# A change to a kernel

A Trainium2 kernel in raw Bass. Each change is traced through the code before it is run; then its result is given, and at the end why.

## The inputs

From the reference program:

~~~python
D_MODEL = 1024
BATCH = 1
SEQ = 128
DEPTH = 2
DEC_BATCH = 1
DEC_SEQ = 512
PAST_LEN = 256
GRID_W = 64
GLA_HEADS = 4
GLA_DV = D_MODEL // 8
GLA_DK = GLA_DV // 2
GLA_RANK = 16
GLA_TAU = 16.0
GLA_CHUNK = 32
GMLP_CHUNK = 128
GMLP_CH = 128
GMLP_GROUPS = (D_MODEL // 2) // GMLP_CH
ATTN_HEADS = 8
ATTN_KV_HEADS = 2
ATTN_HEAD_DIM = 64
ATTN_GROUP = ATTN_HEADS // ATTN_KV_HEADS
WINDOW = 128
ATTN_BLOCK = 128
ROPE_BASE = 10000.0
BRANCH_W = D_MODEL // 2
N_BRANCH = 3
N_GROUPS = 4
EXPERTS_PER_GROUP = 4
N_EXPERTS = N_GROUPS * EXPERTS_PER_GROUP
TOP_K_IN_GROUP = 2
EXPERT_FF = D_MODEL // 4
LN_EPS = 1e-5
IN_WIDTHS = (GLA_HEADS * GLA_DK, GLA_HEADS * GLA_DK, GLA_HEADS * GLA_DV, GLA_HEADS * GLA_DV,
             GLA_RANK, GLA_RANK, 2 * GMLP_GROUPS * GMLP_CH,
             ATTN_HEADS * ATTN_HEAD_DIM, ATTN_KV_HEADS * ATTN_HEAD_DIM, ATTN_KV_HEADS * ATTN_HEAD_DIM,
             N_BRANCH * D_MODEL)
IN_COLS = sum(IN_WIDTHS)
F32 = jnp.float32
~~~

The reference program's inputs, by name, type and shape:

~~~text
x_prompt: float32 [1, 128, 1024]
x_sample: float32 [1, 512, 1024]
state_gla: float32 [1, 2, 2, 4, 64, 128]
cache_k: float32 [1, 2, 256, 2, 64]
cache_v: float32 [1, 2, 256, 2, 64]
c: float32 [1, 1024]
c_ctx: float32 [1024]
ada_w: float32 [2, 1024, 6144]
ada_b: float32 [2, 6144]
w_in: float32 [2, 1024, 6432]
gla_gate_w: float32 [2, 2, 16, 256]
gla_gate_b: float32 [2, 2, 256]
gla_norm_g: float32 [2, 512]
gmlp_ln_g: float32 [2, 512]
gmlp_ln_b: float32 [2, 512]
gmlp_ws: float32 [2, 4, 128, 128]
gmlp_bs: float32 [2, 4, 128]
attn_sink: float32 [2, 8]
w_branch: float32 [2, 3, 512, 1024]
w_out: float32 [2, 1024, 1024]
ln1_g: float32 [2, 1024]
ln1_b: float32 [2, 1024]
ln2_g: float32 [2, 1024]
ln2_b: float32 [2, 1024]
router_group_w: float32 [2, 1024, 4]
router_group_b: float32 [2, 4]
router_expert_w: float32 [2, 1024, 16]
router_expert_b: float32 [2, 16]
expert_w_gate: float32 [2, 16, 1024, 256]
expert_w_up: float32 [2, 16, 1024, 256]
expert_w_down: float32 [2, 16, 256, 1024]
~~~

## The kernel

This version passes the check below. Parts that the changes do not touch are left out, as marked.

~~~python
from contextlib import ExitStack
import numpy as np
import concourse.bass as bass
from concourse import mybir
F32, I32 = mybir.dt.float32, mybir.dt.int32
ALU, ACT, AXL = mybir.AluOpType, mybir.ActivationFunctionType, mybir.AxisListType
P = 128
D = 1024
KD = D // P
DEPTH = 2
T = 5
TOK = T * P
HALF = TOK // 2
CTX = 256
GRID_W = 64
GLA_H, DK, DV, RANK = 4, 64, 128, 16
PAIRS = GLA_H // 2
GLA_TAU = 16.0
HEADS, KV_HEADS, HD = 8, 2, 64
EPS = 1e-5
ALPHA = (2.0 * DEPTH) ** 0.25
NG, EG = 4, 4
NE = NG * EG
FF = D // 4
LOGITS = NG + NE
N_MIXER = 9
TILES = 26
BIG = 1e30
C_AQ, C_AK, C_AV, C_AG, C_LR, C_U, C_V, C_CQ, C_CK, C_MG = 0, 256, 512, 1024, 1536, 1568, 2080, 2592, 3104, 3360
V_ADA, V_NORM, V_GB, V_ROWS = 0, 48, 52, 56
UNITS = T * HEADS
MOD_FIRST, MOD_ALL = 8, 24
RING = 6
BLK = 2048
def head_beside(i):
    return i // 2 if i % 2 == 0 and i < 2 * GLA_H else None
def mod_beside(i):
    b = MOD_FIRST + (i - 5) // 2
    return b if i >= 5 and i % 2 and b < MOD_ALL else 0
def build_tables():
    jobs, blocks = [], []
    def job(eng, *key):
        jobs.append((key, eng))
    def block(name, last):
        blocks.append((name, last))
    job("D", "vec")
    for b in range(MOD_FIRST):
        job("D", "mod", b)
        block(("ada", b), ("mod", b))
    job("D", "modT")
    for k in range(KD):
# ... lines 52 to 100 left out
    for i in range(UNITS + 3):
        h = head_beside(i)
        if h is not None:
            job("A", "ms", h)
        if i < UNITS:
            job("A", "s", i)
        if 2 <= i < UNITS + 2:
            job("A", "pT", i - 2)
        if i >= 4 and i % 2 == 0:
            job("D", "pv", (i - 4) // 2)
        b = mod_beside(i)
        if b:
            job("D", "mod", b)
            block(("ada", b), ("mod", b))
    for half in range(2):
        for n in range(3):
            for q in range(4):
                job("A", "gate", half, n, q)
                job("D", "proj", half, n, q)
            block(("wb", half, n), ("proj", half, n, 3))
            block(("mg", half, n, 0), ("gate", half, n, 1))
            block(("mg", half, n, 1), ("gate", half, n, 3))
    for t in range(T + 2):
        for cb in range(4 if t < T else 0):
            job("D", "y", t, cb)
        if t >= 2:
            job("A", "h2T", t - 2)
    for cb in range(4):
        block(("wout", cb), ("y", T - 1, cb))
    job("D", "logit")
    job("D", "rank")
# ... lines 132 to 150 left out
        number[key] = n
        moved[key] = (eng, count[eng])
    assert len(blocks) % RING == 0
    return jobs, number, moved, blocks, moe_block
JOBS, NUMBER, MOVED, BLOCKS, MOE_BLOCK = build_tables()
BLOCK_NO = {name: n for n, (name, _) in enumerate(BLOCKS)}
PER_TILE = 4
CONST, _at = {}, 0
for _name, _width in (("ident", P), ("ones", P), ("before", P), ("gla_mask", 2 * P), ("att_mask", 2 * P), ("swap", P),
                      ("cos", 4 * P), ("sin", 4 * P), ("run", TOK), ("eps", 1), ("over", 5), ("first", 4),
                      ("tile", TILES)):
    CONST[_name] = (_at, _width)
    _at += _width
CONST_W = _at
def const_tile():
    c = np.zeros((P, CONST_W), np.float32)
    r, q = np.arange(P)[:, None], np.arange(P)[None, :]
    def put(name, values):
        at, width = CONST[name]
        c[:, at:at + width] = values
    put("ident", r == q)
    put("ones", 1.0)
    put("before", r < q)
    put("gla_mask", np.concatenate([r <= q, r >= q], 1))
# ... lines 175 to 177 left out
    for base in range(0, P, 2 * quarter):
        for i in range(quarter):
            swap[base + quarter + i, base + i] = -1.0
            swap[base + i, base + quarter + i] = 1.0
    put("swap", swap)
    freq = np.power(np.float32(10000.0), -np.arange(quarter, dtype=np.float32) / np.float32(quarter)).astype(np.float32)
    tok = np.arange(4 * P)
    row, col = (tok // GRID_W).astype(np.float32), (tok % GRID_W).astype(np.float32)
    ang = np.stack([(row if d % HD < HD // 2 else col) * freq[d % quarter] for d in range(P)]).astype(np.float32)
    put("cos", np.cos(ang))
    put("sin", np.sin(ang))
    put("run", np.broadcast_to((np.arange(TOK) % P != 0), (P, TOK)))
    put("eps", EPS)
    put("over", P * np.arange(5.0)[None, :])
    put("first", np.arange(4.0, 0.0, -1.0)[None, :])
    put("tile", np.arange(float(TILES))[None, :])
    return c
_INS = ["x_prompt", "x_sample", "state_gla", "cache_k", "cache_v", "c", "c_ctx", "ada_w", "ada_b", "w_in",
        "gla_gate_w", "gla_gate_b", "gla_norm_g", "gmlp_ln_g", "gmlp_ln_b", "gmlp_ws", "gmlp_bs", "attn_sink",
        "w_branch", "w_out", "ln1_g", "ln1_b", "ln2_g", "ln2_b", "router_group_w", "router_group_b",
        "router_expert_w", "router_expert_b", "expert_w_gate", "expert_w_up", "expert_w_down"]
_OUTS = [("y", (TOK, D)), ("new_state", (DEPTH, 2, GLA_H, DK, DV)), ("new_k", (DEPTH, P, P)), ("new_v", (DEPTH, P, P))]
def build_program(nc, A):
    with ExitStack() as ctx:
        def sb(name, width, dt=F32, parts=P):
            return ctx.enter_context(nc.sbuf_tensor(name, [parts, width], dt))
        per_layer = []
        def sem(name):
            per_layer.append(ctx.enter_context(nc.semaphore(name)))
            return per_layer[-1]
# ... lines 208 to 211 left out
        mg = sb("mg", KD * TOK)
        xr = sb("xr", T * D)
        ar = sb("ar", 11904)
        vst = sb("vst", P)
        vec = sb("vec", 72)
        mod = sb("mod", 32)
        cs = sb("cs", 16)
# ... lines 219 to 228 left out
        zero = sb("zero", D // 2)
        def cst(name, parts=P):
            at, width = CONST[name]
            return const[0:parts, at:at + width]
        ident = cst("ident")
        eps = cst("eps")
# ... lines 235 to 255 left out
        kvt = ar[:, 5760:7040].rearrange("p (t c) -> p t c", t=T)
        kT = ar[:, 7040:8320].rearrange("p (g t) -> p g t", g=KV_HEADS)
        kcT = ar[:, 8320:8832].rearrange("p (g t) -> p g t", g=KV_HEADS)
        ckn = ar[:, 8832:9088].rearrange("p (a c) -> p a c", a=2)
        cvn = ar[:, 9088:9344].rearrange("p (a c) -> p a c", a=2)
        lr = ar[:, 9344:9984]
        sq = [ar[:, 9984 + 640 * i:10624 + 640 * i] for i in range(2)]
        wsn = ar[:, 9984:10496].rearrange("p (g s) -> p g s", g=4)
        spare = ar[:, 11264:11392]
        s0 = ar[:, 11392:11904].rearrange("p (c v) -> p c v", c=4)
        sig = sq
        gtmp = lr
        bcA = ar[:, 0:4096].rearrange("p (v d) -> p v d", v=4)
        bcB = ar[:, 4096:8192].rearrange("p (v d) -> p v d", v=4)
        ytmp = ar[:, 8192:8448]
        R = {}
        at = 8448
        for name, width in (("lg", T * LOGITS), ("ge", 20), ("G", 20), ("gx", 20), ("gm", 5), ("gs", 5), ("gp", 5),
                            ("es", 20), ("e2", 20), ("E1", 20), ("E2", 20), ("m1", 5), ("m2", 5), ("dq", 5),
                            ("w1", 5), ("w2", 5), ("big", 80), ("M1", 80), ("M2", 80), ("M", 80), ("rk", 96),
                            ("cmp", 80), ("nt", 16), ("end", 16), ("base", 16), ("pos", 10), ("ex", TILES + 1),
                            ("exc", TILES * NE), ("pairs", TILES // 2)):
            R[name] = ar[:, at:at + width]
            at += width
        posi = ctx.enter_context(nc.sbuf_tensor("posi", [P, 10], I32))
        exi = ctx.enter_context(nc.sbuf_tensor("exi", [P, TILES + 1], I32))
# ... lines 282 to 288 left out
        silu, hid = mg[:, 4096:4352], mg[:, 4352:4608]
        hidT = [mg[:, 4608 + 256 * i:4864 + 256 * i].rearrange("p (f s) -> p f s", f=2) for i in range(2)]
        PS = ctx.enter_context(nc.psum_tensor("PS", [P, 4, 1024], F32))
        x_in = A["x"]
        y_out = A["y"]
        mod_rows = A["mod_rows"]
        rows = A["rows"]
        ident_in, const_in, x_in_sem, x_copied, w2_zero, zeroed, zero_set = (
            ctx.enter_context(nc.semaphore(n)) for n in ("ident_in", "const_in", "x_in", "x_copied", "w2_zero", "zeroed", "zero_set"))
        filled, act_moved, dve_moved = sem("filled"), sem("act_moved"), sem("dve_moved")
        landed = [sem(f"landed{i}") for i in range(RING)]
        vectors_in, gates_in, mixer_in, router_in = (sem(n) for n in ("vectors_in", "gates_in", "mixer_in", "router_in"))
        act_step, dve_step = sem("act_step"), sem("dve_step")
        cond_ready = sem("cond_ready")
        abs_done, softplus, decay_ready, exp_ready, qk_ready = (
            sem(n) for n in ("abs_done", "softplus", "decay_ready", "exp_ready", "qk_ready"))
        var_ready, std_ready, vn_ready = sem("var_ready"), sem("std_ready"), sem("vn_ready")
        rope_ready, states_in, square_ready, bra_ready = (
            sem(n) for n in ("rope_ready", "states_in", "square_ready", "bra_ready"))
        negmax, esink, p_ready = sem("negmax"), sem("esink"), sem("p_ready")
        merged, brb_ready, x_back, ln_rows = sem("merged"), sem("brb_ready"), sem("x_back"), sem("ln_rows")
        x1_done, h2_ready, masks_ready, route_ready, scattered = (
            sem(n) for n in ("x1_done", "h2_ready", "masks_ready", "route_ready", "scattered"))
        gexp_in, gexp = sem("gexp_in"), sem("gexp")
        silu_ready = sem("silu_ready")
        xg_in = [sem(f"xg_in{i}") for i in range(2)]
        y_stored = [sem(f"y_stored{i}") for i in range(2)]
# ... lines 316 to 320 left out
        MOVED_SEM = {"A": act_moved, "D": dve_moved}
        def slot(key):
            return PS[:, NUMBER[key] % 4, :]
        def wait_filled(eng, key, more=0):
            eng.wait_ge(filled, NUMBER[key] + 1 + more)
            return slot(key)
        def wait_moved(eng, key, more=0):
            who, n = MOVED[key]
            eng.wait_ge(MOVED_SEM[who], n + more)
        def wait_slot(pe, key):
            n = NUMBER[key]
            if n >= 4:
                wait_moved(pe, JOBS[n - 4][0])
            return slot(key)
        def ring_slot(name):
            s = BLOCK_NO[name] % RING
            return ring[:, s * BLK:(s + 1) * BLK]
        def wait_block(pe, name, more=0):
            n = BLOCK_NO[name]
            pe.wait_ge(landed[n % RING], 16 * (n // RING + 1) + more)
            return ring_slot(name)
        def tok2(ap):
            return ap.rearrange("p (h t) -> p h t", h=2)
        def ps2(ps):
            return ps.rearrange("p (h t) -> p h t", h=2)[:, :, 0:HALF]
        def keys_of(n):
            return P if n == 0 else CTX + (2 if n in (1, 4) else 3) * P
        class Steps:
            def __init__(self, eng, semaphore):
                self.eng, self.semaphore, self.n = eng, semaphore, 0
            def __call__(self, instruction):
                self.n += 1
                instruction.then_inc(self.semaphore, 1)
                self.eng.wait_ge(self.semaphore, self.n)
        with nc.Block() as block:
            @block.scalar
            def _(act):
                act.dma_start(ident, A["const"][:, 0:P]).then_inc(ident_in, 16)
            @block.gpsimd
            def _(pool):
                pool.memset(w2[:, :], 0.0).then_inc(w2_zero, 1)
                pool.memset(zero[:, :], 0.0).then_inc(zero_set, 1)
        with nc.Fori(0, DEPTH) as l:
            with nc.Block() as block:
                def block_source(l, name):
                    kind = name[0]
                    if kind == "ada":
                        return A["ada_w"][l, :, 256 * name[1]:256 * (name[1] + 1)].rearrange("(k p) c -> p k c", p=P)
                    if kind == "win":
                        return A["w_in"][l, :, name[1]:name[1] + name[2]].rearrange("(k p) c -> p k c", p=P)
                    if kind == "wb":
                        return A["w_branch"][l, name[2], :, 512 * name[1]:512 * (name[1] + 1)].rearrange("(k p) c -> p k c", p=P)
                    if kind == "mg":
                        col = C_MG + name[2] * D + 512 * name[1] + 256 * name[3]
                        return A["w_in"][l, :, col:col + 256].rearrange("(k p) c -> p k c", p=P)
                    return A["w_out"][l, :, 256 * name[1]:256 * (name[1] + 1)].rearrange("(k p) c -> p k c", p=P)
# ... lines 377 to 388 left out
                    def strip_load(e, s):
                        strip = ring[:, 3 * s * BLK:(3 * s + 2) * BLK].rearrange("p (k c) -> p k c", k=KD)
                        sp.dma_start(strip[:, :, 0:FF], A["expert_w_gate"][l, e, :, :].rearrange("(k p) f -> p k f", p=P))\
                            .then_inc(landed[3 * s], 16)
                        sp.dma_start(strip[:, :, FF:2 * FF], A["expert_w_up"][l, e, :, :].rearrange("(k p) f -> p k f", p=P))\
                            .then_inc(landed[3 * s + 1], 16)
                    def down_load(e, s):
                        sp.dma_start(ring[:, (3 * s + 2) * BLK:(3 * s + 3) * BLK].rearrange("p (k c) -> p k c", k=2),
                                     A["expert_w_down"][l, e, :, :].rearrange("(k p) d -> p k d", p=P))\
                            .then_inc(landed[3 * s + 2], 16)
                    def rows_load(tile, s):
                        sp.dma_start(xg[s], rows[bass.ds(P * tile, P), :]).then_inc(xg_in[s], 16)
# ... lines 401 to 422 left out
                def vector_loads(l):
                    yield vst[V_ADA:48, :], A["ada_b"][l, :].rearrange("(r c) -> r c", c=P)
                    yield vst[V_NORM:52, :], A["gla_norm_g"][l, :].rearrange("(r c) -> r c", c=P)
                    yield vst[V_GB:56, :], A["gla_gate_b"][l, :, :].rearrange("d (r c) -> (d r) c", c=P)
                    yield vst[56:64, :], A["c"][0, :].rearrange("(r c) -> r c", c=P)
                    yield vst[64:72, :], A["c_ctx"][:].rearrange("(r c) -> r c", c=P)
                def mixer_loads(l):
                    yield wsn, A["gmlp_ws"][l, :, :, :].rearrange("g t s -> t g s")
                    yield lng, A["gmlp_ln_g"][l, :].partition_broadcast(P)
                    yield lnb, A["gmlp_ln_b"][l, :].partition_broadcast(P)
                    yield bsb[:, :].rearrange("p (g t) -> p g t", g=4), A["gmlp_bs"][l, :, :].partition_broadcast(P)
                    yield ckn, A["cache_k"][0, l, :, :, :].rearrange("(a p) g d -> p a (g d)", p=P)
                    yield cvn, A["cache_v"][0, l, :, :, :].rearrange("(a p) g d -> p a (g d)", p=P)
                    for d in range(2):
                        yield s0[:, 2 * d:2 * d + 2, :], A["state_gla"][0, l, d, :, :, :].rearrange("(q h) k v -> (h k) q v", h=2)
                    yield sink[:, 0:HEADS], A["attn_sink"][l, :].partition_broadcast(P)
                def router_loads(l):
                    rw3 = rw[:, :].rearrange("p (k c) -> p k c", k=KD)
                    yield rw3[:, :, 0:NG], A["router_group_w"][l, :, :].rearrange("(k p) c -> p k c", p=P)
                    yield rw3[:, :, NG:LOGITS], A["router_expert_w"][l, :, :].rearrange("(k p) c -> p k c", p=P)
                    yield rb[:, 0:NG], A["router_group_b"][l, :].partition_broadcast(P)
                    yield rb[:, NG:LOGITS], A["router_expert_b"][l, :].partition_broadcast(P)
                @block.gpsimd
                def _(pool):
# ... lines 447 to 470 left out
                    pool.wait_ge(kv_out, 16 * 6)
                    wait_moved(pool, ("mod", MOD_ALL - 1))
                    for vector in range(4):
                        pool.dma_start(mod_rows[vector, :, :], late_rows[vector]).then_inc(mod_stored, 16)
# ... lines 475 to 492 left out
                    for t in range(T):
                        for w in range(2):
                            pool.indirect_dma_start(rows, bass.IndirectOffsetOnAxis(ap=posi[:, 2 * t + w:2 * t + w + 1], axis=0),
                                                    h2[:, t, :], None).then_inc(scattered, 16)
                    pool.wait_ge(scattered, 16 * 2 * T)
                    pool.wait_ge(experts_done, 1)
# ... lines 499 to 515 left out
                def _(pe):
                    def mm(out, lhsT, rhs, start, stop):
                        return nc.tensor.matmul(out, lhsT, rhs, start=start, stop=stop, skip_group_check=True)
                    def turn(out, in_):
                        n = in_.shape[0]
                        return nc.tensor.transpose(out, in_, ident[0:n, 0:n])
                    def feature_major(key, w, rhs3, cols, k0=0):
                        ps = wait_slot(pe, key)
                        k_n = w.shape[1]
                        m = cols.stop - cols.start
                        for h in range(2):
                            for k in range(k_n):
                                last = mm(ps[0:m, 512 * h:512 * h + HALF], w[:, k, cols], rhs3[:, k0 + k, HALF * h:HALF * (h + 1)],
                                          k == 0, k == k_n - 1)
                        last.then_inc(filled, 1)
                    def token_major(key, w, lhs3, t):
                        ps = wait_slot(pe, key)
                        n = w.shape[2]
                        for k in range(KD):
                            last = mm(ps[:, 0:n], lhs3[:, k, P * t:P * (t + 1)], w[:, k, :], k == 0, k == KD - 1)
                        last.then_inc(filled, 1)
                    def view(ap, k):
                        return ap.rearrange("p (k c) -> p k c", k=k)
                    pe.wait_ge(ident_in, 16)
                    pe.wait_ge(vectors_in, 16 * 5)
                    ps = wait_slot(pe, ("vec",))
                    turn(ps[:, 0:72], vst[0:72, :]).then_inc(filled, 1)
                    pe.wait_ge(cond_ready, 1)
                    cs3 = cs[:, :].rearrange("p (c k) -> p k c", c=2)
                    def modulation(b):
                        ps = wait_slot(pe, ("mod", b))
                        w = view(wait_block(pe, ("ada", b)), KD)
                        for k in range(KD):
                            mm(ps[0:2, 0:256], cs3[:, k, :], w[:, k, :], k == 0, False)
                        for ct in range(2):
                            r = V_ADA + 2 * b + ct
                            last = mm(ps[0:2, P * ct:P * (ct + 1)], ident[0:48, r:r + 1].to_broadcast([48, 2]), vst[0:48, :], False, ct == 1)
                        last.then_inc(filled, 1)
                    for b in range(MOD_FIRST):
                        modulation(b)
                    wait_moved(pe, ("mod", MOD_FIRST - 1))
                    ps = wait_slot(pe, ("modT",))
                    for f in range(2 * KD):
# ... lines 559 to 567 left out
                    for k in range(KD):
                        wait_moved(pe, ("hT", k))
                    w = view(wait_block(pe, ("win", C_LR, 32))[:, 0:32 * KD], KD)
                    feature_major(("lr",), w, h3, slice(0, 32))
                    for name, col in (("aq", C_AQ), ("ak", C_AK)):
                        w = view(wait_block(pe, ("win", col, 256)), KD)
                        for c in range(2):
                            feature_major((name, c), w, h3, slice(P * c, P * (c + 1)))
                    wait_moved(pe, ("lr",))
                    pe.wait_ge(gates_in, 16 * 2)
                    for c in range(4):
# ... lines 579 to 583 left out
                        name, col = ("vtok", C_V) if c < 2 else ("av", C_AV)
                        w = view(wait_block(pe, ("win", col + 256 * (c % 2), 256)), KD)
                        for t in range(T):
                            token_major((name, c % 2, t), w, h3, t)
                    for name, col in (("ag", C_AG), ("u", C_U), ("cq", C_CQ)):
                        for c in range(4):
                            if c % 2 == 0:
                                w = view(wait_block(pe, ("win", col + P * c, 256)), KD)
                            feature_major((name, c), w, h3, slice(P * (c % 2), P * (c % 2) + P))
                    w = view(wait_block(pe, ("win", C_CK, 256)), KD)
                    for t in range(T):
                        token_major(("ckv", t), w, h3, t)
# ... lines 596 to 615 left out
                    for c in range(4 + KV_HEADS):
                        wait_moved(pe, ("cq", c) if c < 4 else ("kT", c - 4))
                        ps = wait_slot(pe, ("rot", c))
                        src = br3[:, 8 + c, P:TOK] if c < 4 else kT[:, c - 4, P:TOK]
                        mm(ps[:, 0:4 * P], cst("swap"), src, True, True).then_inc(filled, 1)
                    pe.wait_ge(vn_ready, 1)
                    wait_moved(pe, ("wsT",))
# ... lines 623 to 672 left out
                    def head_squares(h):
                        pe.wait_ge(square_ready, h + 1)
                        ps = wait_slot(pe, ("ms", h))
                        for half in range(2):
                            last = mm(ps[:, 512 * half:512 * half + HALF], cst("ones"), sq[h % 2][:, HALF * half:HALF * (half + 1)],
                                      True, True)
                        last.then_inc(filled, 1)
                    pe.wait_ge(rope_ready, 6)
                    wait_moved(pe, ("kcT",))
                    def local_tiles(n):
                        return [0] if n == 0 else list(range(max(1, n - 1), min(4, n + 1) + 1))
                    for i in range(UNITS + 3):
# ... lines 685 to 712 left out
                        if i >= 4 and i % 2 == 0:
# ... lines 714 to 716 left out
                            ps = wait_slot(pe, ("pv", m))
                            for j in range(2):
                                g = (2 * pair + j) // 4
                                values = [] if n == 0 else [cvn[:, a, HD * g:HD * (g + 1)] for a in range(2)]
                                values += [kvt[:, a, P + HD * g:P + HD * (g + 1)] for a in local_tiles(n)]
                                for a, v in enumerate(values):
                                    last = mm(ps[64 * j:64 * j + 64, 0:P], v, pTbuf[(2 * m + j) % 4][:, P * a:P * (a + 1)],
                                              a == 0, a == len(values) - 1)
                            last.then_inc(filled, 1)
                        if mod_beside(i):
                            modulation(mod_beside(i))
                    pe.wait_ge(bra_ready, GLA_H)
                    pe.wait_ge(brb_ready, 4)
                    wait_moved(pe, ("pv", UNITS // 2 - 1))
                    for half in range(2):
                        for n in range(3):
                            wb = view(wait_block(pe, ("wb", half, n)), 4)
                            for q in range(4):
                                if q % 2 == 0:
                                    w = view(wait_block(pe, ("mg", half, n, q // 2)), KD)
                                feature_major(("gate", half, n, q), w, h3, slice(P * (q % 2), P * (q % 2) + P))
                                feature_major(("proj", half, n, q), wb, br3, slice(P * q, P * (q + 1)), 4 * n)
                    pe.wait_ge(merged, KD)
                    w = [view(wait_block(pe, ("wout", cb)), KD) for cb in range(4)]
                    for t in range(T + 2):
                        for cb in range(4 if t < T else 0):
                            ps = wait_slot(pe, ("y", t, cb))
                            for k in range(KD):
                                last = mm(ps[:, 0:256], mg3[:, k, P * t:P * (t + 1)], w[cb][:, k, :], k == 0, k == KD - 1)
                            last.then_inc(filled, 1)
                        if t >= 2:
                            pe.wait_ge(h2_ready, t - 1)
# ... lines 749 to 767 left out
                    def gate_up(j, n):
                        wait_moved(pe, ("xg", j), 4 * n)
                        wait_block(pe, ("gate", j), 16 * n)
                        wait_block(pe, ("up", j), 16 * n)
                        strip = view(ring[:, 3 * (j % 2) * BLK:(3 * (j % 2) + 2) * BLK], KD)
                        ps = slot(("gu", j))
                        for k in range(KD):
                            last = mm(ps[:, 0:2 * FF], xgT[j % 2][:, k, :], strip[:, k, :], k == 0, k == KD - 1)
                        last.then_inc(filled, 1)
                    def down(j, n):
                        wait_moved(pe, ("ht", j), 4 * n)
                        w = view(wait_block(pe, ("down", j), 16 * n), 2)
                        ps = slot(("dn", j))
                        for half in range(2):
                            for f in range(2):
                                last = mm(ps[:, 512 * half:512 * (half + 1)], hidT[j % 2][:, f, :], w[:, f, 512 * half:512 * (half + 1)],
                                          f == 0, f == 1)
                        last.then_inc(filled, 1)
                    def rows_turned(j, n):
                        pe.wait_ge(xg_in[j % 2], 16 * (j // 2 + 1) + 16 * n)
                        ps = slot(("xg", j))
                        for k in range(KD):
                            last = turn(ps[:, P * k:P * (k + 1)], xg[j % 2][:, P * k:P * (k + 1)])
                        last.then_inc(filled, 1)
                    def hidden_turned(j, n):
                        wait_moved(pe, ("gu", j), 4 * n)
                        ps = slot(("ht", j))
                        for f in range(2):
                            last = turn(ps[:, P * f:P * (f + 1)], hid[:, P * f:P * (f + 1)])
                        last.then_inc(filled, 1)
# ... lines 798 to 819 left out
                def _(act):
                    step = Steps(act, act_step)
                    def f(out, in_, func, **kw):
                        return nc.scalar.activation(out, in_, func, **kw)
                    def moved(instruction):
                        instruction.then_inc(act_moved, 1)
                    for dst, src in vector_loads(l):
                        act.dma_start(dst, src).then_inc(vectors_in, 16)
                    def root(t, before):
                        act.wait_ge(var_ready, before + t + 1)
                        f(st[:, 40 + t:41 + t], st[:, 13 + 2 * t:14 + 2 * t], ACT.Sqrt, bias=eps).then_inc(std_ready, 1)
                    wait_moved(act, ("vec",))
                    f(cs[:, :], vec[:, 56:72], ACT.Silu).then_inc(cond_ready, 1)
                    wait_moved(act, ("modT",))
                    for k in range(1, KD, 2):
# ... lines 835 to 861 left out
                    act.wait_ge(var_ready, T)
                    f(st[:, 40:45], st[:, 12:22].rearrange("p (t v) -> p t v", v=2)[:, :, 1], ACT.Sqrt, bias=eps).then_inc(std_ready, 1)
                    for c in range(4):
                        ps = wait_filled(act, ("u", c))
# ... lines 866 to 879 left out
                    def head_square(h):
                        if h >= 2:
                            act.wait_ge(bra_ready, h - 1)
                        f(sq[h % 2], oT[:, h, :], ACT.Square).then_inc(square_ready, 1)
                    def head_root(h):
                        ps = wait_filled(act, ("ms", h))
                        moved(f(tok2(sq[h % 2]), ps2(ps), ACT.Sqrt, scale=1.0 / DV, bias=eps))
# ... lines 887 to 912 left out
                    for half in range(2):
                        for n in range(3):
                            for q in range(4):
                                ps = wait_filled(act, ("gate", half, n, q))
                                if m >= 2:
                                    before = divmod(m - 2, 12)
                                    wait_moved(act, ("proj", before[0], before[1] // 4, before[1] % 4))
                                moved(f(tok2(sig[m % 2]), ps2(ps), ACT.Sigmoid))
                                m += 1
# ... lines 922 to 932 left out
                    def silu_of(s, more):
                        ps = wait_filled(act, ("gu", s), more)
                        f(silu, ps[:, 0:FF], ACT.Silu).then_inc(silu_ready, 1)
                    def hidden_moved(s, more):
                        ps = wait_filled(act, ("ht", s), more)
                        moved(f(hidT[s % 2], ps[:, 0:2 * P].rearrange("p (f s) -> p f s", f=2), ACT.Copy))
                    def rows_stored(s, more, stores, tile):
                        ps = wait_filled(act, ("dn", s), more)
                        act.wait_ge(y_stored[s % 2], 16 * stores + 16)
                        moved(f(ys[s % 2], ps, ACT.Copy))
                        wait_moved(act, ("dn", s), moved_more)
                        act.dma_start(rows[bass.ds(P * tile, P), :], ys[s % 2]).then_inc(y_stored[s % 2], 16)
# ... lines 945 to 979 left out
                def _(dve):
                    step = Steps(dve, dve_step)
                    V = nc.vector
                    def moved(instruction):
                        instruction.then_inc(dve_moved, 1)
                    def bc(ap, shape):
                        return ap.to_broadcast(shape)
                    def tt(out, a, b, op):
                        return V.tensor_tensor(out, a, b, op)
                    def stats(x, t, width):
                        parts = width // 512
                        for i in range(parts):
                            last = V.bn_stats(st[:, 6 * i:6 * i + 6], x[:, 512 * i:512 * (i + 1)])
                        step(last)
                        V.bn_aggr(st[:, 12 + 2 * t:14 + 2 * t], st[:, 0:6 * parts]).then_inc(var_ready, 1)
                        dve.wait_ge(var_ready, var_before + t + 1)
                    def normalise(x, t):
                        step(V.tensor_scalar(x, x, st[:, 12 + 2 * t:13 + 2 * t], st[:, 50 + t:51 + t], ALU.subtract, ALU.mult))
                    def one_hot(out, x, top, size):
                        x3_, o3 = (a.rearrange("p (t g) -> p t g", t=T) for a in (x, out))
                        g3 = R["gx"].rearrange("p (t g) -> p t g", t=T)
                        step(tt(g3, x3_, bc(top.unsqueeze(2), [P, T, size]), ALU.is_equal))
                        step(tt(g3, g3, bc(cst("first").unsqueeze(1), [P, T, size]), ALU.mult))
                        step(V.tensor_reduce(R["gs"], g3, AXL.X, ALU.max))
                        step(tt(o3, g3, bc(R["gs"].unsqueeze(2), [P, T, size]), ALU.is_equal))
                    ps = wait_filled(dve, ("vec",))
                    moved(V.tensor_copy(vec[:, :], ps[:, 0:72]))
                    wait_moved(dve, ("vec",))
                    def modulation(b):
                        ps = wait_filled(dve, ("mod", b))
                        vector, at = b // 4, 256 * (b % 4)
                        dst = first_rows[:, D * vector + at:D * vector + at + 256] if vector < 2 else late_rows[vector - 2][:, at:at + 256]
                        if vector in (1, 4):
                            moved(V.tensor_scalar(dst, ps[0:2, 0:256], 1.0, None, ALU.add))
                        else:
                            moved(V.tensor_copy(dst, ps[0:2, 0:256]))
                    for b in range(MOD_FIRST):
                        modulation(b)
                    ps = wait_filled(dve, ("modT",))
                    moved(V.tensor_copy(mod[:, :], ps[:, 0:32]))
                    wait_moved(dve, ("modT",))
                    for k in range(0, KD, 2):
                        ps = wait_filled(dve, ("hT", k))
                        V.tensor_scalar(h3[:, k, 0:P], ps[:, 0:P], mod3[:, 8 + k, 1:2], mod3[:, k, 1:2], ALU.mult, ALU.add)
                        moved(V.tensor_scalar(h3[:, k, P:TOK], ps[:, P:TOK], mod3[:, 8 + k, 0:1], mod3[:, k, 0:1], ALU.mult, ALU.add))
                    for c in range(2):
                        ps = wait_filled(dve, ("ak", c))
# ... lines 1027 to 1036 left out
                            step(V.tensor_tensor_scan(bufB, cst("run"), bufM, 0.0, ALU.mult, ALU.add))
                        else:
                            step(V.tensor_tensor_scan(bufB[:, ::-1], cst("run"), bufM[:, ::-1], 0.0, ALU.mult, ALU.add))
# ... lines 1040 to 1059 left out
                    step(tt(vtok, vtok, bc(lng.unsqueeze(1), [P, T, 512]), ALU.mult))
                    tt(vtok, vtok, bc(lnb.unsqueeze(1), [P, T, 512]), ALU.add).then_inc(vn_ready, 1)
                    dve.wait_ge(vn_ready, 1)
                    for c in range(4):
# ... lines 1064 to 1071 left out
                    for c in range(4 + KV_HEADS):
# ... lines 1073 to 1076 left out
                        wait_moved(dve, ("rot", c))
                        tt(x, x, tmp5[:, 0:4 * P], ALU.add).then_inc(rope_ready, 1)
                        dve.wait_ge(rope_ready, c + 1)
                    for g in range(4):
# ... lines 1081 to 1114 left out
                    def head_gated(h):
                        wait_moved(dve, ("ms", h))
                        wait_moved(dve, ("ag", h))
                        step(V.reciprocal(sq[h % 2], sq[h % 2]))
                        step(V.scalar_tensor_tensor(out=oT[:, h, :], in0=oT[:, h, :], scalar=vec[:, V_NORM + h:V_NORM + h + 1],
                                                       in1=sq[h % 2], op0=ALU.mult, op1=ALU.mult))
                        tt(br3[:, h, :], br3[:, h, :], oT[:, h, :], ALU.mult).then_inc(bra_ready, 1)
                    for i in range(UNITS + 3):
# ... lines 1123 to 1130 left out
                        if 1 <= i <= UNITS:
# ... lines 1132 to 1135 left out
                            if u >= 3:
                                wait_filled(dve, ("pT", u - 3))
                            V.tensor_scalar(diag[u % 3], ident, sm[:, 12:13], None, ALU.mult).then_inc(p_ready, 1)
                        if i and head_beside(i - 1) is not None:
                            head_gated(head_beside(i - 1))
                        if i >= 4 and i % 2 == 0:
                            m = (i - 4) // 2
                            n, pair = divmod(m, HEADS // 2)
                            ps = wait_filled(dve, ("pv", m))
                            moved(V.tensor_copy(br3[:, 8 + pair, P * n:P * (n + 1)], ps[:, 0:P]))
                        if mod_beside(i):
                            modulation(mod_beside(i))
                    m = 0
                    for half in range(2):
                        for n in range(3):
                            for q in range(4):
                                out = tok2(mg3[:, 4 * half + q, :])
                                ps = wait_filled(dve, ("proj", half, n, q))
                                wait_moved(dve, ("gate", half, n, q))
                                if n == 0:
                                    moved(tt(out, ps2(ps), tok2(sig[m % 2]), ALU.mult))
                                else:
                                    moved(tt(tok2(gtmp), ps2(ps), tok2(sig[m % 2]), ALU.mult))
                                    wait_moved(dve, ("proj", half, n, q))
                                    last = tt(out, out, tok2(gtmp), ALU.add)
                                    if n == 2:
                                        last.then_inc(merged, 1)
                                        dve.wait_ge(merged, 4 * half + q + 1)
                                    else:
                                        step(last)
                                m += 1
                    dve.wait_ge(merged, KD)
                    dve.wait_ge(x_back, 16)
                    dve.wait_ge(mod_rows_in, 16 * 6)
                    dve.wait_ge(ln_rows, 16 * 2)
                    var_before = T
                    for t in range(T + 1):
                        if t < T:
                            for cb in range(4):
                                cols = slice(256 * cb, 256 * (cb + 1))
# ... lines 1176 to 1181 left out
                        if t:
# ... lines 1183 to 1186 left out
                            step(tt(x3[:, u, :], x3[:, u, :], bcA[:, 2, :], ALU.mult))
                            tt(x3[:, u, :], x3[:, u, :], bcA[:, 3, :], ALU.add).then_inc(x1_done, 1)
                            c = 0 if u == 0 else 1
                            dve.wait_ge(x1_done, u + 1)
                            step(tt(h2[:, u, :], x3[:, u, :], bcB[:, c, :], ALU.mult))
                            tt(h2[:, u, :], h2[:, u, :], bcB[:, 2 + c, :], ALU.add).then_inc(h2_ready, 1)
                    ps = wait_filled(dve, ("logit",))
                    lg = R["lg"].rearrange("p (t c) -> p t c", t=T)
# ... lines 1195 to 1223 left out
                    for name, one in (("M1", "E1"), ("M2", "E2")):
# ... lines 1225 to 1227 left out
                        step(tt(m4, m4, bc(e4, [P, T, NG, EG]), ALU.mult))
                    tt(R["M"], R["M1"], R["M2"], ALU.add).then_inc(masks_ready, 1)
                    ps = wait_filled(dve, ("rank",))
                    moved(V.tensor_copy(R["rk"], ps[:, 0:NE * (T + 1)]))
# ... lines 1232 to 1250 left out
                    step(V.tensor_reduce(R["ex"][:, TILES:TILES + 1], R["pairs"], AXL.X, ALU.add))
                    V.tensor_scalar(exi[:, :], R["ex"], float(NE - 1), None, ALU.min).then_inc(route_ready, 1)
                    def rows_moved(s, more):
                        ps = wait_filled(dve, ("xg", s), more)
                        moved(V.tensor_copy(xgT[s % 2], ps.rearrange("p (k s) -> p k s", k=KD)))
                    def hidden(s, more, tile):
                        ps = wait_filled(dve, ("gu", s), more)
                        dve.wait_ge(silu_ready, tile + 1)
                        moved(tt(hid, ps[:, FF:2 * FF], silu, ALU.mult))
# ... lines 1260 to 1273 left out
                    for t in range(T + 1):
                        if t < T:
# ... lines 1276 to 1280 left out
                            step(tt(out, out, bcA[:, 0 if t == 0 else 1, :], ALU.mult))
                            V.scalar_tensor_tensor(out=x, in0=x, scalar=ALPHA, in1=out, op0=ALU.mult, op1=ALU.add).then_inc(yg_used, 1)
                            dve.wait_ge(yg_used, t + 1)
                            stats(x, t, D)
# ... lines 1285 to 1288 left out
                        if t:
                            u = t - 1
                            dve.wait_ge(x_norm, u + 1)
                            step(tt(x3[:, u, :], x3[:, u, :], bcA[:, 2, :], ALU.mult))
                            tt(x3[:, u, :], x3[:, u, :], bcA[:, 3, :], ALU.add).then_inc(x2_done, 1)
            nc.gpsimd.dma_reset()
            for semaphore in per_layer:
                nc.gpsimd.sem_clear(semaphore)
            nc.all_engine_barrier()
def launch_arrays(nc, arrays):
    A = {}
    for name, a in arrays.items():
        A[name] = nc.dram_tensor(f"in_{name}_dram", a.shape, mybir.dt.from_np(a.dtype), kind="ExternalInput").ap()
    for name, shape in _OUTS:
        A[name] = nc.dram_tensor(f"out_{name}_dram", shape, F32, kind="ExternalOutput").ap()
    A["mod_rows"] = nc.dram_tensor("mod_rows", (4, 2, D), F32, kind="Internal").ap()
    A["rows"] = nc.dram_tensor("rows", ((TILES + 1) * P, D), F32, kind="Internal").ap()
    return A
def kernel(**inputs):
    import concourse.bacc as _bacc
    from concourse.bass_utils import run_bass_kernel_spmd as _run
    arrays = {n: np.ascontiguousarray(inputs[n]) for n in _INS[2:]}
    arrays["x"] = np.concatenate([np.asarray(inputs["x_prompt"])[0], np.asarray(inputs["x_sample"])[0]], 0)
    arrays["const"] = const_tile()
    nc = _bacc.Bacc("TRN2", target_bir_lowering=False, num_devices=1)
    build_program(nc, launch_arrays(nc, arrays))
    r = _run(nc, [{f"in_{n}_dram": a for n, a in arrays.items()}], core_ids=[0]).results[0]
    y, state, k, v = (r[f"out_{n}_dram"] for n, _ in _OUTS)
    return (y[None, 0:P], y[None, P:TOK], state[None], k.reshape(1, DEPTH, P, KV_HEADS, HD), v.reshape(1, DEPTH, P, KV_HEADS, HD))
~~~

## The check

Each version is built for the chip and then run in the instruction-level simulator with its race detector on. The run must end, and the outputs must be finite and agree with the reference within bounds. A version can fail by a data race, a semaphore race, a deadlock, NaN or inf, wrong values, a read of memory that it has not written, or a refusal by the build. The simulator fills memory that was never written with NaN and refuses most reads of bytes that still belong to an earlier tile.

## Change 1, to the kernel above

~~~diff
--- before.py
+++ after.py
@@ -34,9 +34,8 @@
 BLK = 2048
 def head_beside(i):
     return i // 2 if i % 2 == 0 and i < 2 * GLA_H else None
-def mod_beside(i):
-    b = MOD_FIRST + (i - 5) // 2
-    return b if i >= 5 and i % 2 and b < MOD_ALL else 0
+def mod_beside(m):
+    return MOD_FIRST + m if MOD_FIRST + m < MOD_ALL else 0
 def build_tables():
     jobs, blocks = [], []
     def job(eng, *key):
@@ -108,18 +107,19 @@
             job("A", "pT", i - 2)
         if i >= 4 and i % 2 == 0:
             job("D", "pv", (i - 4) // 2)
-        b = mod_beside(i)
-        if b:
-            job("D", "mod", b)
-            block(("ada", b), ("mod", b))
     for half in range(2):
         for n in range(3):
             for q in range(4):
                 job("A", "gate", half, n, q)
                 job("D", "proj", half, n, q)
+                b = mod_beside(12 * half + 4 * n + q)
+                if b:
+                    job("D", "mod", b)
+                    block(("ada", b), ("mod", b))
+                if q == 1:
+                    block(("mg", half, n, 0), ("gate", half, n, 1))
+            block(("mg", half, n, 1), ("gate", half, n, 3))
             block(("wb", half, n), ("proj", half, n, 3))
-            block(("mg", half, n, 0), ("gate", half, n, 1))
-            block(("mg", half, n, 1), ("gate", half, n, 3))
     for t in range(T + 2):
         for cb in range(4 if t < T else 0):
             job("D", "y", t, cb)
@@ -157,7 +157,7 @@
 PER_TILE = 4
 CONST, _at = {}, 0
 for _name, _width in (("ident", P), ("ones", P), ("before", P), ("gla_mask", 2 * P), ("att_mask", 2 * P), ("swap", P),
-                      ("cos", 4 * P), ("sin", 4 * P), ("run", TOK), ("eps", 1), ("over", 5), ("first", 4),
+                      ("cos", 4 * P), ("sin", 4 * P), ("run", TOK), ("eps", 1), ("over", 5), ("pick", 3), ("first", 4),
                       ("tile", TILES)):
     CONST[_name] = (_at, _width)
     _at += _width
@@ -188,6 +188,7 @@
     put("sin", np.sin(ang))
     put("run", np.broadcast_to((np.arange(TOK) % P != 0), (P, TOK)))
     put("eps", EPS)
+    put("pick", np.array([[1.0, 0.0, 1.0]]))
     put("over", P * np.arange(5.0)[None, :])
     put("first", np.arange(4.0, 0.0, -1.0)[None, :])
     put("tile", np.arange(float(TILES))[None, :])
@@ -266,6 +267,7 @@
         sig = sq
         gtmp = lr
         bcA = ar[:, 0:4096].rearrange("p (v d) -> p v d", v=4)
+        acc = [ar[:, 8192 + 512 * i:8704 + 512 * i] for i in range(2)]
         bcB = ar[:, 4096:8192].rearrange("p (v d) -> p v d", v=4)
         ytmp = ar[:, 8192:8448]
         R = {}
@@ -299,7 +301,7 @@
         landed = [sem(f"landed{i}") for i in range(RING)]
         vectors_in, gates_in, mixer_in, router_in = (sem(n) for n in ("vectors_in", "gates_in", "mixer_in", "router_in"))
         act_step, dve_step = sem("act_step"), sem("dve_step")
-        cond_ready = sem("cond_ready")
+        cond_ready, acc_ready = sem("cond_ready"), sem("acc_ready")
         abs_done, softplus, decay_ready, exp_ready, qk_ready = (
             sem(n) for n in ("abs_done", "softplus", "decay_ready", "exp_ready", "qk_ready"))
         var_ready, std_ready, vn_ready = sem("var_ready"), sem("std_ready"), sem("vn_ready")
@@ -544,9 +546,14 @@
                     cs3 = cs[:, :].rearrange("p (c k) -> p k c", c=2)
                     def modulation(b):
                         ps = wait_slot(pe, ("mod", b))
-                        w = view(wait_block(pe, ("ada", b)), KD)
-                        for k in range(KD):
-                            mm(ps[0:2, 0:256], cs3[:, k, :], w[:, k, :], k == 0, False)
+                        if b < MOD_FIRST:
+                            w = view(wait_block(pe, ("ada", b)), KD)
+                            for k in range(KD):
+                                mm(ps[0:2, 0:256], cs3[:, k, :], w[:, k, :], k == 0, False)
+                        else:
+                            pe.wait_ge(acc_ready, b - MOD_FIRST + 1)
+                            for c in range(2):
+                                mm(ps[0:2, 0:256], cst("pick")[:, c:c + 2], acc[b % 2][:, 256 * c:256 * (c + 1)], c == 0, False)
                         for ct in range(2):
                             r = V_ADA + 2 * b + ct
                             last = mm(ps[0:2, P * ct:P * (ct + 1)], ident[0:48, r:r + 1].to_broadcast([48, 2]), vst[0:48, :], False, ct == 1)
@@ -723,8 +730,6 @@
                                     last = mm(ps[64 * j:64 * j + 64, 0:P], v, pTbuf[(2 * m + j) % 4][:, P * a:P * (a + 1)],
                                               a == 0, a == len(values) - 1)
                             last.then_inc(filled, 1)
-                        if mod_beside(i):
-                            modulation(mod_beside(i))
                     pe.wait_ge(bra_ready, GLA_H)
                     pe.wait_ge(brb_ready, 4)
                     wait_moved(pe, ("pv", UNITS // 2 - 1))
@@ -736,6 +741,9 @@
                                     w = view(wait_block(pe, ("mg", half, n, q // 2)), KD)
                                 feature_major(("gate", half, n, q), w, h3, slice(P * (q % 2), P * (q % 2) + P))
                                 feature_major(("proj", half, n, q), wb, br3, slice(P * q, P * (q + 1)), 4 * n)
+                                b = mod_beside(12 * half + 4 * n + q)
+                                if b:
+                                    modulation(b)
                     pe.wait_ge(merged, KD)
                     w = [view(wait_block(pe, ("wout", cb)), KD) for cb in range(4)]
                     for t in range(T + 2):
@@ -1013,6 +1021,18 @@
                             moved(V.tensor_scalar(dst, ps[0:2, 0:256], 1.0, None, ALU.add))
                         else:
                             moved(V.tensor_copy(dst, ps[0:2, 0:256]))
+                    def accumulate(b):
+                        w = wait_block(dve, ("ada", b)).rearrange("p (k c) -> p k c", k=KD)
+                        for k in range(KD):
+                            for c in range(2):
+                                out, scalar = acc[b % 2][:, 256 * c:256 * (c + 1)], cs[:, KD * c + k:KD * c + k + 1]
+                                if k == 0:
+                                    last = V.tensor_scalar(out, w[:, k, :], scalar, None, ALU.mult)
+                                else:
+                                    last = V.scalar_tensor_tensor(out=out, in0=w[:, k, :], scalar=scalar, in1=out, op0=ALU.mult, op1=ALU.add)
+                            if k < KD - 1:
+                                step(last)
+                        last.then_inc(acc_ready, 1)
                     for b in range(MOD_FIRST):
                         modulation(b)
                     ps = wait_filled(dve, ("modT",))
@@ -1143,12 +1163,12 @@
                             n, pair = divmod(m, HEADS // 2)
                             ps = wait_filled(dve, ("pv", m))
                             moved(V.tensor_copy(br3[:, 8 + pair, P * n:P * (n + 1)], ps[:, 0:P]))
-                        if mod_beside(i):
-                            modulation(mod_beside(i))
                     m = 0
                     for half in range(2):
                         for n in range(3):
                             for q in range(4):
+                                if mod_beside(m):
+                                    accumulate(mod_beside(m))
                                 out = tok2(mg3[:, 4 * half + q, :])
                                 ps = wait_filled(dve, ("proj", half, n, q))
                                 wait_moved(dve, ("gate", half, n, q))
@@ -1163,6 +1183,8 @@
                                         dve.wait_ge(merged, 4 * half + q + 1)
                                     else:
                                         step(last)
+                                if mod_beside(m):
+                                    modulation(mod_beside(m))
                                 m += 1
                     dve.wait_ge(merged, KD)
                     dve.wait_ge(x_back, 16)
~~~

### Trace

1. The hunks in order.
- `mod_beside(m)` now returns 8+m for m = 0..15, else 0.
- `build_tables`: jobs ("mod", 8..23) and blocks ("ada", 8..23) move from the attention loop to the gate/proj loop. The block order per (half, n) changes: ("wb", half, n) was first and is now last.
- `CONST` gains "pick", width 3.
- `const_tile` writes [1, 0, 1] into "pick" on all partitions.
- `acc[i]` = `ar[:, 8192+512i : 8704+512i]`.
- New semaphore `acc_ready`, cleared per layer.
- PE `modulation(b)` for b ≥ 8 waits on `acc_ready` and multiplies "pick" with `acc[b % 2]`.
- The PE call moves from the attention loop to after each proj job.
- DVE gains `accumulate(b)`, which reads ring block ("ada", b) and `cs`.
- The DVE `modulation` call moves; `accumulate` opens each trip and `modulation` closes it.

2. Arithmetic of the new path. `cs3[:, k, c]` is `cs[:, 8c+k]`, the same column as the scalar `cs[:, KD * c + k]`. After `accumulate`, `acc[p, 256c+j]` = Σ_k w[p,k,j]·cs[p,8c+k]. For c = 0, lhsT is `pick[:, 0:2]` = [1, 0], which puts the partition sum in row 0 and 0 in row 1. For c = 1, lhsT is [0, 1], which adds the sum to row 1. Only c = 0 has start set; the Trainium skill, page "PSUM — Partial Sum Buffer", states that later matmuls add where the written bit is set, and c = 0 sets columns 0..255. The bias matmuls then add as before. The values match the old form. All operands are fp32 in SBUF from partition 0, lhsT [128, 2] and rhs [128, 256], which is a legal shape.

3. Job order. The table lists gate, proj, mod per trip. PE issues gate, proj, mod; DVE moves proj, then mod; ACT moves gate. `MOVED` counts agree with the issue order. The block count is unchanged, since 16 ada blocks only move, so `len(blocks) % RING == 0` still holds.

4. Block order. Let B be the first block number of this phase. For (half 0, n 0) the table emits:
- q=0: ada8 = B
- q=1: ada9 = B+1, then mg(0,0,0) = B+2
- q=2: ada10 = B+3
- q=3: ada11 = B+4
- after the q loop: mg(0,0,1) = B+5, then wb(0,0) = B+6

With `RING = 6`, `ring_slot` gives B+6 the slot B % 6, the slot of ada8. Before the change wb(0,0) stood first in its group, and its slot's earlier tenant belonged to the attention phase.

5. When may wb(0,0) be loaded? The loader body lies in the left-out lines 377 to 388. The printed table pairs each block with its last job, `block(("ada", b), ("mod", b))`, so the slot of ada8 is recorded as in use until job ("mod", 8). The six slots hold six different blocks B..B+5, and wb(0,0) has no other slot.

6. PE on trip (0, 0, 0). The first line of the n loop is `wb = view(wait_block(pe, ("wb", half, n)), 4)`, which waits for `landed[B % 6]` ≥ 16·((B+6)//6 + 1). That is one increment of 16 beyond ada8's own landing, 16·(B//6 + 1), so only the wb load satisfies it. `modulation(8)` on PE is issued after gate(0,0,0) and proj(0,0,0), both behind this wait. Job ("mod", 8) therefore cannot be filled before wb(0,0) lands, and DVE's `modulation(8)` starts with `wait_filled(dve, ("mod", b))`, so it cannot be moved either.

7. The cycle. The wb(0,0) load waits for ("mod", 8), as step 5's pairing records. ("mod", 8) waits for PE to pass `wait_block(pe, ("wb", 0, 0))`. That wait needs the wb(0,0) load. Does DVE break it? DVE runs `accumulate(8)` once ada8 has landed and increments `acc_ready` to 1, then stops at `wait_filled(dve, ("proj", 0, 0, 0))`. `acc_ready` is waited on only by PE inside `modulation`, in the printed lines; the table still names ("mod", 8), not the accumulate, as the releasing event. Whether the loader tests `filled` or `dve_moved` for that job does not matter: both come after the PE wait. ACT stands at `wait_filled(act, ("gate", 0, 0, 0))`, and Pool at `wait_moved(pool, ("mod", MOD_ALL - 1))`. No engine can advance, in layer 0, on any schedule.

8. Later groups. Groups (0,1), (0,2) and (1,0) carry m = 4..15 and also have seven blocks with wb last, six after the group's first ada (12, 16, 20), so the same cycle would recur. Groups (1,1) and (1,2) have three blocks, which fit in the ring.

9. Is something met earlier? `accumulate(8)` does run before the stall and writes `acc[0]` = `ar[:, 8192:8704]`. That overlaps `kT` (7040..8320) and `kcT` (8320..8832), read by PE's score matmuls in left-out lines. DVE's last attention trip is i = 42, with `wait_filled(dve, ("pv", 19))`. Job ("s", 39) is issued at i = 39, ahead of that pv job, and the Trainium skill, page "PSUM — Partial Sum Buffer", states that matmuls start and complete in program order. The last reads of `kT` and `kcT` are complete before the write. `acc[1]` = 8704..9216 overlaps `cvn` (9088..9344), read by the pv matmuls, and the same wait covers them; `accumulate(9)` is not reached anyway.

10. Inside `accumulate(8)`. At k = 0 both halves are written by `tensor_scalar` without being read, so no unwritten byte is read. Each k issues two instructions on disjoint columns and `step(last)` waits on the second; the c = 0 instruction carries no increment of its own, and k+1 reads its output. The wait on the following instruction of the FIFO queue stands between them; a detector complaint here is possible but not shown by the printed lines. The read of `cs`, written by ACT with `cond_ready`, has no direct DVE wait, yet DVE waited on `filled` for ("mod", 0), which PE issued after `pe.wait_ge(cond_ready, 1)`; that chain orders it. The ring read follows `wait_block(dve, ...)`.

11. Remaining places, beyond the stall. `acc[b % 2]` is rewritten at b+2, after DVE's `wait_filled` for ("mod", b), which covers PE's reads. `ytmp` (8192..8448) is used after `dve.wait_ge(merged, KD)`, past mod 23. `late_rows` is now written during the gate phase; its definition is left out. Growth is three constant columns and one semaphore, too small to matter.

12. Weighing. The build has legal operands and an unchanged block count. The new accesses of `accumulate(8)`, which execute before the stall, are ordered by the ("pv", 19) wait and the steps, with a small doubt in step 10. The ring cycle of steps 4 to 7 holds on every schedule, given that a slot is reloaded only after the last job recorded for its tenant. The forecast is a hang in layer 0 at `wait_block(pe, ("wb", 0, 0))`.

Verdict before the run: it deadlocks (chance of passing: 3 in 100).

### Result

The version deadlocked.

~~~text
DeadlockException: Deadlock detected!
simulate(): machine quiescent with 7 timeline(s) still parked — deadlock:
  Core 0: PE waits for SP, SP waits for PE.
  The program has branches, so an instruction said to be still to come may never run.
  Core 0: PE is stuck at I-2477 (EventSemaphore, just before kernel.py:520): landed4 (Sem114) is 64 and must be >= 80. SP I-115 (DMACopy, kernel.py:386) adds 16 on each pass of its loop, and SP is stuck in that loop at I-6467; 11 more instructions would add to it.
  Core 0: SP is stuck at I-6467 (FusedRegOps, just before kernel.py:386): filled (Sem107) is 210 and must be >= 213. PE I-810 (Matmult, kernel.py:523) adds 1 on each pass of its loop, and PE is stuck in that loop at I-2477; 317 more instructions would add to it.
  Core 0: DVE is stuck at I-5371 (EventSemaphore, just before kernel.py:996): filled (Sem107) is 210 and must be >= 212. PE I-810 (Matmult, kernel.py:523) adds 1 on each pass of its loop, and PE is stuck in that loop at I-2477; 317 more instructions would add to it.
  Core 0: ACT is stuck at I-4203 (Activation, kernel.py:831): filled (Sem107) is 210 and must be >= 211. PE I-810 (Matmult, kernel.py:523) adds 1 on each pass of its loop, and PE is stuck in that loop at I-2477; 317 more instructions would add to it.
  Core 0: PL is stuck at I-692 (DMACopy, kernel.py:476): dve_moved (Sem109) is 75 and must be >= 107. DVE I-4467 (TensorCopy, kernel.py:1014) adds 1 on each pass of its loop, and DVE is stuck in that loop at I-5371; 145 more instructions would add to it.
~~~

## Trying a fix

Steps 4 to 7 found it. PE at `landed4` 64 of 80 awaits block 28, `("wb", 0, 0)`; SP's `filled` 213 is `("mod", 8)`, after gate 211 and proj 212. Moving wb alone first would put `("mg", 0, 0, 1)` sixth behind it, so that mg must move forward too.

~~~diff
--- before.py
+++ after.py
@@ -110,4 +110,6 @@
     for half in range(2):
         for n in range(3):
+            block(("wb", half, n), ("proj", half, n, 3))
+            block(("mg", half, n, 0), ("gate", half, n, 1))
             for q in range(4):
                 job("A", "gate", half, n, q)
@@ -118,7 +120,5 @@
                     block(("ada", b), ("mod", b))
                 if q == 1:
-                    block(("mg", half, n, 0), ("gate", half, n, 1))
-            block(("mg", half, n, 1), ("gate", half, n, 3))
-            block(("wb", half, n), ("proj", half, n, 3))
+                    block(("mg", half, n, 1), ("gate", half, n, 3))
     for t in range(T + 2):
         for cb in range(4 if t < T else 0):
~~~

Each seven-block group now runs wb, mg 0, two ada, mg 1, two ada. Only the last ada waits for `("proj", half, n, 3)`, and PE fills that without it: the slot four jobs back is ACT's gate. The next wb waits only for `("gate", half, n, 1)`. Counts and the last six blocks match the original. The risks are `late_rows`, whose place is not printed, and a first full run of `accumulate`. Chance of passing: 82 in 100.

The patched version passed the check.

The pass confirms that the new block order removes the ring cycle; the patched version was not run on a chip. It cures the fault and keeps the new modulation path. It takes back only the move of wb to the end of its group, and places both mg blocks earlier. In the patched order ada 11 waits for `("proj", 0, 0, 3)`. "The next wb waits only for" the gate job is false if SP loads in table order, as is likely: that ada stands before it.

## Why change 1 failed

The deciding rule is that a slot is reloaded only after its tenant's last job is filled. It comes from the pairing `block(("ada", b), ("mod", b))` and from SP's wait in the message. The PE wait on wb also stands in the passing kernel, where wb(0,0) came first in its group and its slot's earlier tenant belonged to the attention phase.

A chip would hang as well (not run): the code fixes both semaphore waits, so neither can be met on any schedule.

The trace in hindsight. Steps 4 to 7 decided it, by the right cause, and they hold.

Step 5 inferred the loader's rule from the table because the loader is left out. SP's wait for `filled` confirms it and settles step 7's open point: the loader tests `filled`. Pool's 107 is 75 plus 32 DVE jobs, ("mod", 23).

Step 9 rested partly on left-out score matmuls and omitted that `acc[1]` also overlaps `kcT` and `ckn`. The patched version keeps `accumulate` unchanged and passes, so the race detector accepts step 10's doubtful read. Step 8's later cycles were not reached in the failing run.

To carry over. When a change reorders or inserts blocks in a fixed-size load ring, number the blocks and find, for each one, the block a ring length earlier. Check that this earlier block's releasing job can be filled without any engine having to pass a wait on the new block first, or, where the loader works in order, a wait on any block loaded after it.
